# A change to a kernel

A Trainium2 kernel in raw Bass for eight cores. Each change is traced through the code before it is run; then its result is given, and at the end why.

## The reference

~~~python
import math
import jax, jax.numpy as jnp
from jax import lax
import numpy as np
D_MODEL = 2048
BATCH = 8
SEQ = 2048
DEPTH = 1
D_ATT = D_MODEL // 2
ATT_HEAD_DIM = 128
N_ATT_HEADS = D_ATT // ATT_HEAD_DIM
Q_BLOCK = 128
D_SSD = D_MODEL
SSD_HEAD_DIM = 64
N_SSD_HEADS = D_SSD // SSD_HEAD_DIM
SSD_GROUPS = 8
D_STATE = 128
CONV_K = 4
CHUNK = 128
D_XBC = D_SSD + 2 * SSD_GROUPS * D_STATE
D_MIX = D_ATT + D_SSD
PROJ_SIZES = (D_ATT, D_ATT, D_ATT, N_ATT_HEADS, D_ATT, D_SSD, D_XBC, N_SSD_HEADS)
D_PROJ = sum(PROJ_SIZES)
NORM_EPS = 1e-5
kernel_name = "fox_ssd_parallel_heads_deepnorm"
def _split_points(sizes):
    pts, acc = [], 0
    for s in sizes[:-1]:
        acc += s
        pts.append(acc)
    return pts
def layer_norm(v, g, b):
    vf = v.astype(jnp.float32)
    mu = jnp.mean(vf, axis=-1, keepdims=True)
    var = jnp.mean(jnp.square(vf - mu), axis=-1, keepdims=True)
    out = (vf - mu) * lax.rsqrt(var + NORM_EPS) * g.astype(jnp.float32) + b.astype(jnp.float32)
    return out.astype(v.dtype)
def fox_attention(q, k, v, log_f):
    b, l, h, d = q.shape
    nb = l // Q_BLOCK
    scale = 1.0 / math.sqrt(d)
    F = jnp.cumsum(log_f.astype(jnp.float32), axis=1)
    Fk = F.transpose(0, 2, 1)
    kf = k.astype(jnp.float32)
    vf = v.astype(jnp.float32)
    qb = q.astype(jnp.float32).reshape(b, nb, Q_BLOCK, h, d).transpose(1, 0, 2, 3, 4)
    Fq = Fk.reshape(b, h, nb, Q_BLOCK).transpose(2, 0, 1, 3)
    q_pos = jnp.arange(l).reshape(nb, Q_BLOCK)
    k_pos = jnp.arange(l)
    def block(args):
        qi, Fi, pos = args
        s = jnp.einsum('bqhd,bkhd->bhqk', qi, kf) * scale
        s = s + (Fi[..., :, None] - Fk[..., None, :])
        s = jnp.where(pos[:, None] >= k_pos[None, :], s, -jnp.inf)
        p = jax.nn.softmax(s, axis=-1)
        return jnp.einsum('bhqk,bkhd->bqhd', p, vf)
    out = lax.map(block, (qb, Fq, q_pos))
    return out.transpose(1, 0, 2, 3, 4).reshape(b, l, h * d)
def causal_depthwise_conv(u, w, bias):
    c = u.shape[-1]
    out = lax.conv_general_dilated(
        u, w[:, None, :].astype(u.dtype), window_strides=(1,), padding=[(CONV_K - 1, 0)],
        dimension_numbers=('NWC', 'WIO', 'NWC'), feature_group_count=c)
    return out + bias
def ssd_chunked(xs, dt, A, Bm, Cm):
    b, l, H, P = xs.shape
    G, N = Bm.shape[2], Bm.shape[3]
    r = H // G
    c = l // CHUNK
    X = xs.astype(jnp.float32).reshape(b, c, CHUNK, G, r, P)
    dtc = dt.reshape(b, c, CHUNK, G, r)
    Bc = Bm.astype(jnp.float32).reshape(b, c, CHUNK, G, N)
    Cc = Cm.astype(jnp.float32).reshape(b, c, CHUNK, G, N)
    a_cs = jnp.cumsum(dtc * A.reshape(G, r), axis=2)
    Xdt = X * dtc[..., None]
    a_t = a_cs.transpose(0, 1, 3, 4, 2)
    seg = a_t[..., :, None] - a_t[..., None, :]
    causal = jnp.tril(jnp.ones((CHUNK, CHUNK), dtype=bool))
    decay = jnp.exp(jnp.where(causal, seg, -jnp.inf))
    cb = jnp.einsum('bclgn,bcsgn->bcgls', Cc, Bc)
    m = cb[:, :, :, None] * decay
    y_diag = jnp.einsum('bcgrls,bcsgrp->bclgrp', m, Xdt)
    decay_end = jnp.exp(a_cs[:, :, -1:] - a_cs)
    states = jnp.einsum('bclgn,bclgr,bclgrp->bcgrpn', Bc, decay_end, Xdt)
    chunk_decay = jnp.exp(a_cs[:, :, -1])
    def step(carry, inp):
        st, dec = inp
        return carry * dec[..., None, None] + st, carry
    init = jnp.zeros((b, G, r, P, N), jnp.float32)
    _, prev = lax.scan(step, init, (states.transpose(1, 0, 2, 3, 4, 5), chunk_decay.transpose(1, 0, 2, 3)))
    prev = prev.transpose(1, 0, 2, 3, 4, 5)
    y_off = jnp.einsum('bclgn,bcgrpn,bclgr->bclgrp', Cc, prev, jnp.exp(a_cs))
    return (y_diag + y_off).reshape(b, l, H, P)
def gated_group_rmsnorm(y, z, w):
    b, l, d = y.shape
    u = (y.astype(jnp.float32) * jax.nn.silu(z.astype(jnp.float32))).reshape(b, l, SSD_GROUPS, d // SSD_GROUPS)
    u = u * lax.rsqrt(jnp.mean(jnp.square(u), axis=-1, keepdims=True) + NORM_EPS)
    return u.reshape(b, l, d) * w.astype(jnp.float32)
def hybrid_mixer(x, w_in, b_forget, conv_w, conv_b, dt_bias, a_log, d_skip, ssd_norm_w, w_out):
    b, l, _ = x.shape
    proj = x @ w_in
    q, k, v, f_logit, z_att, z_ssd, xbc, dt_raw = jnp.split(proj, _split_points(PROJ_SIZES), axis=-1)
    log_f = jax.nn.log_sigmoid(f_logit.astype(jnp.float32) + b_forget.astype(jnp.float32))
    att = fox_attention(q.reshape(b, l, N_ATT_HEADS, ATT_HEAD_DIM),
                        k.reshape(b, l, N_ATT_HEADS, ATT_HEAD_DIM),
                        v.reshape(b, l, N_ATT_HEADS, ATT_HEAD_DIM), log_f)
    att = att * jax.nn.silu(z_att.astype(jnp.float32))
    xbc = jax.nn.silu(causal_depthwise_conv(xbc, conv_w, conv_b))
    xs, Bm, Cm = jnp.split(xbc, [D_SSD, D_SSD + SSD_GROUPS * D_STATE], axis=-1)
    xs = xs.reshape(b, l, N_SSD_HEADS, SSD_HEAD_DIM)
    dt = jax.nn.softplus(dt_raw.astype(jnp.float32) + dt_bias.astype(jnp.float32))
    A = -jnp.exp(a_log.astype(jnp.float32))
    y = ssd_chunked(xs, dt, A, Bm.reshape(b, l, SSD_GROUPS, D_STATE), Cm.reshape(b, l, SSD_GROUPS, D_STATE))
    y = y + d_skip.astype(jnp.float32)[:, None] * xs.astype(jnp.float32)
    y = gated_group_rmsnorm(y.reshape(b, l, D_SSD), z_ssd, ssd_norm_w)
    mixed = jnp.concatenate([att, y], axis=-1).astype(x.dtype)
    return mixed @ w_out
def setup_inputs(seed: int = 0) -> dict:
    key = jax.random.key(seed)
    ks = jax.random.split(key, 12)
    beta = (8.0 * DEPTH) ** -0.25
    x = jax.random.normal(ks[0], (BATCH, SEQ, D_MODEL), jnp.float32)
    w_in = jax.random.normal(ks[1], (DEPTH, D_MODEL, D_PROJ), jnp.float32) * D_MODEL ** -0.5
    b_forget = 2.0 + 0.5 * jax.random.normal(ks[2], (DEPTH, N_ATT_HEADS), jnp.float32)
    conv_w = jax.random.normal(ks[3], (DEPTH, CONV_K, D_XBC), jnp.float32) * CONV_K ** -0.5
    conv_b = 0.02 * jax.random.normal(ks[4], (DEPTH, D_XBC), jnp.float32)
    dt0 = jnp.exp(jax.random.uniform(ks[5], (DEPTH, N_SSD_HEADS), jnp.float32,
                                     math.log(1e-3), math.log(1e-1)))
    dt_bias = dt0 + jnp.log(-jnp.expm1(-dt0))
    a_log = jnp.log(jax.random.uniform(ks[6], (DEPTH, N_SSD_HEADS), jnp.float32, 1.0, 16.0))
    d_skip = 1.0 + 0.1 * jax.random.normal(ks[7], (DEPTH, N_SSD_HEADS), jnp.float32)
    ssd_norm_w = 1.0 + 0.1 * jax.random.normal(ks[8], (DEPTH, D_SSD), jnp.float32)
    w_out = jax.random.normal(ks[9], (DEPTH, D_MIX, D_MODEL), jnp.float32) * (D_MIX ** -0.5) * beta
    ln_g = 1.0 + 0.1 * jax.random.normal(ks[10], (DEPTH, D_MODEL), jnp.float32)
    ln_b = 0.02 * jax.random.normal(ks[11], (DEPTH, D_MODEL), jnp.float32)
    return {"x": x, "w_in": w_in, "b_forget": b_forget, "conv_w": conv_w, "conv_b": conv_b,
            "dt_bias": dt_bias, "a_log": a_log, "d_skip": d_skip, "ssd_norm_w": ssd_norm_w,
            "w_out": w_out, "ln_g": ln_g, "ln_b": ln_b}
def reference(x, w_in, b_forget, conv_w, conv_b, dt_bias, a_log, d_skip, ssd_norm_w, w_out, ln_g, ln_b):
    alpha = (2.0 * DEPTH) ** 0.25
    for i in range(DEPTH):
        h = hybrid_mixer(x, w_in[i], b_forget[i], conv_w[i], conv_b[i], dt_bias[i], a_log[i],
                         d_skip[i], ssd_norm_w[i], w_out[i])
        x = layer_norm(alpha * x + h.astype(x.dtype), ln_g[i], ln_b[i])
    return x
~~~

## The kernel

This version passes the check below. Parts that the changes do not touch are left out, as marked.

~~~python
import math
import numpy as np
import ml_dtypes
import concourse.bass as bass
import concourse.mybir as mybir
from concourse.bass_utils import run_bass_kernel_spmd
F32 = mybir.dt.float32
BF16 = mybir.dt.bfloat16
I32 = mybir.dt.int32
AF = mybir.ActivationFunctionType
ALU = mybir.AluOpType
L = 2048
# ... lines 13 to 19 left out
ENGS = ("pe", "act", "dve", "pool", "sp")
# ... lines 21 to 27 left out
class Prog:
# ... lines 29 to 40 left out
    def _collect(self, eng, reads, writes):
# ... lines 42 to 53 left out
        for b in reads:
# ... lines 55 to 68 left out
    def _mark(self, tok, reads, writes):
        for b in reads:
# ... lines 71 to 75 left out
    def op(self, eng, fn, reads=(), writes=(), signal=True):
        self._sem(eng)
        ex = [b for b in reads if b.excl and b not in writes]
        if ex:
            writes = list(writes) + ex
        waits = self._collect(eng, reads, writes)
# ... lines 82 to 87 left out
        self._mark(tok, reads, writes)
# ... lines 89 to 91 left out
    def dma(self, eng, pairs, key, reads=(), writes=(), **kw):
        key = "d:" + key
        self._sem(key)
        waits = self._collect(eng, reads, writes)
        for i, (o, a) in enumerate(pairs):
            def fn(e, o=o, a=a):
                return e.dma_start(out=o, in_=a, **kw)
            self.ops[eng].append((waits if i == 0 else {}, fn, (key, 16)))
        self.cnt[key] += 16 * len(pairs)
        tok = (key, self.cnt[key])
        self.snap[tok] = dict(self.known[eng])
        self._mark(tok, reads, writes)
        self.nwaits += len(waits)
        return tok
# ... lines 106 to 117 left out
    def emit(self):
        nc = self.nc
        from contextlib import ExitStack
        with ExitStack() as st:
# ... lines 122 to 140 left out
            block.sync(run("sp"))
def inherit(news, olds):
    for n in news:
        for o in olds:
            for k, v in list(o.r.items()) + ([o.w] if o.w else []):
                if n.r.get(k, 0) < v:
                    n.r[k] = v
# ... lines 148 to 157 left out
    def alloc(self, shape, dtype, name="t"):
        esz = 2 if dtype == BF16 else 4
        nbytes = int(np.prod(shape[1:])) * esz
        off = (self.cur + 31) // 32 * 32
        self.offs[name] = off
        assert off + nbytes <= self.top, "SBUF overflow %s need %d at %d top %d" % (name, nbytes, off, self.top)
        self.cur = off + nbytes
        self.peak = max(self.peak, self.cur)
        self.n += 1
        return self.nc.alloc_sbuf_tensor_at("%s_%s%d" % (name, self.tag, self.n), list(shape), dtype, offset=off)
# ... lines 168 to 200 left out
CP_FIELDS = [("ident", 128), ("mask4", 512), ("ones", 512), ("selAneg", 1024),
             ("sel127", 128), ("prm3", 3), ("dskip", 32), ("normw", 2048), ("lng", 2048),
# ... lines 203 to 221 left out
def make_cpack(b_forget, conv_w, conv_b, dt_bias, a_log, d_skip, ssd_norm_w, ln_g, ln_b):
    offs, tot = cp_layout()
    cp = np.zeros((128, tot), np.float32)
    def put(name, arr):
        o, w = offs[name]
        cp[:, o:o + w] = arr
# ... lines 228 to 250 left out
    put("normw", np.tile(ssd_norm_w[None, :], (128, 1)))
# ... lines 252 to 257 left out
    return cp
# ... lines 259 to 270 left out
def build_program(dbg=False, phases=3):
# ... lines 272 to 281 left out
    mixs = nc.dram_tensor("mixs", [16, 128, 24, 128], BF16, kind="ExternalOutput" if dbg else "Internal").ap()
    b_mix = [[] for _ in range(16)]
    cbs_d = nc.dram_tensor("cbs_d", [2, 8, 512], BF16, kind="Internal").ap()
    b_cbsd = Buf("cbs_d")
    wob = nc.dram_tensor("wob", [128, 24, D], BF16, kind="Internal").ap()
    b_wob = [Buf("wob%d" % i) for i in range(24)]
    acs_d = nc.dram_tensor("acs_d", [8, 16, 4, 128], F32, kind="Internal").ap()
    b_acsd = Buf("acs_d")
# ... lines 290 to 293 left out
    def cp(name, a=0, b=None):
        o, w = coffs[name]
        if b is None:
            b = w
        return cpack[:, o + a:o + b]
    def MM(outap, lhsT, rhs, start, stop, reads, writes, signal=None):
        if signal is None:
            signal = stop
        return p.op("pe", lambda e: e.matmul(outap, lhsT, rhs, start=start, stop=stop), reads, writes, signal)
    def TR(outap, in_, ident, reads, writes, signal=True):
        return p.op("pe", lambda e: e.transpose(outap, in_, ident), reads, writes, signal)
    def ACT(outap, in_, func, reads, writes, bias=None, scale=1.0, accum=None):
# ... lines 306 to 312 left out
        return p.op("act", fn, reads, writes)
    def TT(eng, outap, in0, in1, op, reads, writes):
        return p.op(eng, lambda e: e.tensor_tensor(out=outap, in0=in0, in1=in1, op=op), reads, writes)
    def TS(eng, outap, in0, s1, s2, op0, op1, reads, writes):
# ... lines 317 to 320 left out
        return p.op(eng, fn, reads, writes)
    def STT(eng, outap, in0, scalar, in1, op0, op1, reads, writes):
        return p.op(eng, lambda e: e.scalar_tensor_tensor(out=outap, in0=in0, scalar=scalar, in1=in1,
                                                          op0=op0, op1=op1), reads, writes)
    def CPY(eng, outap, in_, reads, writes):
        if eng == "act":
            return p.op("act", lambda e: e.copy(out=outap, in_=in_), reads, writes)
        return p.op(eng, lambda e: e.tensor_copy(out=outap, in_=in_), reads, writes)
# ... lines 329 to 337 left out
    mask4_bf = mem.alloc([128, 512], BF16, "mask4")
# ... lines 339 to 342 left out
    b_const = Buf("const")
# ... lines 344 to 356 left out
    def SILU2(outap, psum_ap, reads, writes, in_view=None, tt_view=None):
        k = tti[0] % 2
        tti[0] += 1
        ACT(ttb[k][:, :], psum_ap, AF.Tanh, reads, [b_tt[k]], scale=0.5)
        tv = ttb[k][:, :] if tt_view is None else tt_view(ttb[k][:, :])
        pv = psum_ap if in_view is None else in_view(psum_ap)
        STT("dve", outap, tv, 1.0, pv, ALU.add, ALU.mult, [b_tt[k]] + list(reads), writes)
    p.dma("pool", [(ident_bf[:, :], cp("ident")), (mask4_bf[:, :], cp("mask4")), (ones_bf[:, :], cp("ones")),
                   ], "constbf", writes=[b_const])
    p.dma("sp", [(ident_f[:, :], cp("ident")), (ones_f[:, :], cp("ones", 0, 128)), (prm[:, 0:3], cp("prm3")),
                 (dskip[:, :], cp("dskip"))], "constf", writes=[b_const, b_prm])
    slab_i = [0]
    def load_slab(name):
# ... lines 370 to 374 left out
        p.dma("pool", [(dst, src)], "slab%d" % i, writes=[b_slab[i]])
# ... lines 376 to 379 left out
    for kc in range(16):
        p.dma("pool", [(xT_bf[:, :, kc, :], xTv[:, kc, :].rearrange("p (q w) -> p q w", q=4))], "xT%d" % kc,
# ... lines 382 to 392 left out
    b_q = [Buf("q%d" % i) for i in range(3)]; b_k = [Buf("k%d" % i) for i in range(3)]
# ... lines 394 to 400 left out
    def load_vz(hp):
        o, W = woffs["vz%d" % hp]
        src = wpack[:, o:o + 16 * W].rearrange("p (kc w) -> p kc w", w=W)
        p.dma("pool", [(vz_slab[:, :, :], src)], "vz", writes=[b_vz])
    def load_qk(h):
        o, W = woffs["qk%d" % h]
        src = wpack[:, o:o + 16 * W].rearrange("p (kc w) -> p kc w", w=W)
        p.dma("pool", [(slabs[h % 2][:, :, :], src)], "slab%d" % (h % 2), writes=[b_slab[h % 2]])
    def gen_vz(hp):
        vs = hp % 2
        for t in range(16):
# ... lines 412 to 421 left out
            STT("dve", gz[vs][:, t, :], ttb[k][:, 0:256], 1.0, banks[bk][:, 256:512], ALU.add, ALU.mult,
                [b_tt[k], bkb[bk]], [b_gz[vs]])
            yield
    def gen_qk(h):
        slab, bs = slabs[h % 2], b_slab[h % 2]
        hs = h % 3
        for j in range(2):
            for g4 in range(4):
# ... lines 430 to 435 left out
                if j == 0:
                    ACT(qT[hs][:, g4 * 512:(g4 + 1) * 512], banks[bk][:, :], AF.Copy, [bkb[bk]], [b_q[hs]],
                        scale=SCALE)
                else:
                    CPY("dve", kT[hs][:, g4 * 512:(g4 + 1) * 512], banks[bk][:, :], [bkb[bk]], [b_k[hs]])
# ... lines 441 to 459 left out
    p.dma("sp", [(s127[:, :], cp("sel127"))], "s127", writes=[b_s127])
    p.op("dve", lambda e: e.memset(vp[0][:, :, :, 128:130], 2.0), [], [b_vp[0]])
    load_vz(0)
    p.dma("pool", [(selA_bf[:, :, :].rearrange("p a b -> p (a b)"), cp("selAneg"))], "selA", writes=[b_const])
# ... lines 464 to 467 left out
    p.dma("sp", [(cbg_f[:, :], cpack[0:8, coffs["convbg"][0]:coffs["convbg"][0] + 512])], "cbg", writes=[b_cbg])
    CPY("dve", cbg_h[:, :], cbg_f[:, :], [b_cbg], [b_cbg])
    TT("dve", cbg_l[:, :], cbg_f[:, :], cbg_h[:, :], ALU.subtract, [b_cbg], [b_cbg])
    p.dma("sp", [(cbs_d[0], cbg_h[:, :]), (cbs_d[1], cbg_l[:, :])], "cbsd", reads=[b_cbg], writes=[b_cbsd])
    TS("dve", prm[:, 3:4], prm[:, 0:1], -1.0, None, ALU.mult, None, [b_const], [b_prm])
    ACT(prm[:, 5:6], prm[:, 2:3], AF.Exp, [b_prm], [b_prm])
    TS("dve", prm[:, 4:5], prm[:, 5:6], -1.0, None, ALU.mult, None, [b_prm], [b_prm])
    def split3(src, bsrc, dst, bdst):
        CPY("dve", dst[:, :], src[:, :], [bsrc], [bdst])
        TT("dve", r1[:, :], src[:, :], dst[:, :], ALU.subtract, [bsrc, bdst], [b_r1])
        CPY("dve", dst[32:64, :], r1[32:64, :], [b_r1], [bdst])
        CPY("dve", tmpb[64:96, :], r1[64:96, :], [b_r1], [b_tmpb])
        TT("dve", r1[64:96, :], r1[64:96, :], tmpb[64:96, :], ALU.subtract, [b_r1, b_tmpb], [b_r1])
# ... lines 481 to 502 left out
    p.op("dve", lambda e: e.tensor_tensor_scan(out=Gf[:, :], data0=ones_f[:, 0:1].to_broadcast([128, L]),
                                               data1=Gf[:, :], initial=0.0, op0=ALU.mult, op1=ALU.add),
         [b_G, b_const], [b_G])
# ... lines 506 to 508 left out
    for c in range(16):
        p.op("dve", lambda e, c=c: e.tensor_tensor_scan(
            out=acsT[:, c * 128:(c + 1) * 128], data0=ones_f[:, 0:1].to_broadcast([128, 128]),
            data1=dtA[:, c * 128:(c + 1) * 128], initial=0.0, op0=ALU.mult, op1=ALU.add), [b_dtA, b_const], [b_acs])
    p.dma("sp", [(acs_d[g].rearrange("c h l -> h c l"),
                  acsT[4 * g:4 * g + 4, :].rearrange("h (c l) -> h c l", c=16)) for g in range(8)],
          "acsd", reads=[b_acs], writes=[b_acsd])
    if phases >= 1:
        for _ in gen_vz(0):
            pass
        load_vz(1)
    for t in range(16):
        TR(banks[2][:, t * 8:(t + 1) * 8], Gf[0:8, t * 128:(t + 1) * 128], ident_f[0:8, 0:8],
           [b_G, b_const], [bkb[2]], signal=(t == 15))
    for (src, bsrc, bk) in ((dtT, b_dtT, 3), (acsT, b_acs, 4), (dtA, b_dtA, 5)):
        for c in range(16):
            TR(banks[bk][:, c * 32:(c + 1) * 32], src[0:32, c * 128:(c + 1) * 128], ident_f[0:32, 0:32],
               [bsrc, b_const], [bkb[bk]], signal=(c == 15))
# ... lines 527 to 531 left out
    for g in range(1, 4):
        TT("dve", G_off[:, g - 1, 0:4 * g, :], G_tok[:, 0:4 * g, :],
           g_r[:, g - 1, :].unsqueeze(1).to_broadcast([128, 4 * g, 8]), ALU.subtract,
           [b_Gtok, b_dG], [b_Gtok])
        TT("dve", dG[:, 4 * g - 4:4 * g, :], G_tok[:, 4 * g:4 * g + 4, :],
           g_r[:, g - 1, :].unsqueeze(1).to_broadcast([128, 4, 8]), ALU.subtract,
# ... lines 538 to 543 left out
    for c in range(16):
        MM(banks[6][:, c * 32:(c + 1) * 32], ones_f[:, :], dtA_tok[:, c, :], c == 0, c == 15,
           [b_atok, b_const], [bkb[6]])
    ACT(fl(cd_bc), banks[6][:, :], AF.Exp, [bkb[6]], [b_ssdc])
    ACT(fl(ea_tok), fl(a_tok), AF.Exp, [b_atok], [b_ssdc])
    TT("dve", fl(dtde), banks[6][:, :], fl(a_tok), ALU.subtract, [bkb[6], b_atok], [b_ssdc])
    ACT(fl(dtde), fl(dtde), AF.Exp, [b_ssdc], [b_ssdc])
    TT("dve", fl(dtde), fl(dtde), fl(dt_tok), ALU.mult, [b_ssdc], [b_ssdc])
    for tbl in (dt_tok, dtde, ea_tok):
        TS("dve", fl(tbl), fl(tbl), 0.5, None, ALU.mult, None, [b_ssdc], [b_ssdc])
    TS("dve", dskip[:, :], dskip[:, :], 0.5, None, ALU.mult, None, [b_const], [b_const])
    TS("dve", fl(nb_tok), fl(dt_tok), 1e-18, None, ALU.max, None, [b_ssdc], [b_ssdc])
    ACT(fl(nb_tok), fl(nb_tok), AF.Ln, [b_ssdc], [b_ssdc])
    TT("dve", fl(nb_tok), fl(nb_tok), fl(a_tok), ALU.subtract, [b_ssdc, b_atok], [b_ssdc])
    if phases >= 1:
        for _ in gen_qk(0):
            pass
# ... lines 561 to 564 left out
    if phases >= 1:
# ... lines 566 to 578 left out
        inherit(b_q[1:] + b_k[1:] + b_gz[1:] + b_vp[1:] + b_P + b_acc + b_rv + b_atg + b_att, m1_bufs)
        for _ in gen_qk(1):
            pass
# ... lines 582 to 584 left out
        in_att = [False]
        offs_of.update(att_offs)
        o = offs_of
        RA = Mem(nc, o["Fst"], o["gz0"])
        RB = Mem(nc, o["gz0"], o["vz_slab"])
        RC = Mem(nc, o["vz_slab"], m1)
        RD1 = Mem(nc, m1, o["qT2"])
        RE = Mem(nc, o["qT2"], o["gz1"])
        RD2 = Mem(nc, o["gz1"], mem.top)
        for r_ in (RA, RB, RC, RD1, RE, RD2):
            r_.offs = offs_of
            r_.tag = "r"
        for i in (2, 3):
            slabs.append(RC.alloc([128, 16, 256], BF16, "slab%d" % i))
            b_slab.append(Buf("slab%d" % i))
        uT = RB.alloc([128, 4, 515], BF16, "uT")
        dg = [RB.alloc([128, 16, 128], BF16, "dg0"), RD1.alloc([128, 16, 128], BF16, "dg1")]
        cbst = [RB.alloc([128, 512], BF16, "cbst0"), RD1.alloc([128, 512], BF16, "cbst1")]
        BT = [RB.alloc([128, 512], BF16, "BT%d" % i) for i in range(2)]
        CT = [RB.alloc([128, 512], BF16, "CT%d" % i) for i in range(2)]
# ... lines 605 to 620 stand in the diff
        uf = [RD2.alloc([128, 256], F32, "uf%d" % i) for i in range(6)]
        cb_bf = [RA.alloc([128, 128], BF16, "cb_bf%d" % i) for i in range(2)]
        dec_bf = [RA.alloc([128, 512], BF16, "dec%d" % i) for i in range(2)]
        MT_bf = [RA.alloc([128, 512], BF16, "MT%d" % i) for i in range(2)]
        Xdd = [RA.alloc([128, 256], BF16, "Xdd%d" % i) for i in range(2)]
        xd = [RA.alloc([128, 256], F32, "xd%d" % i) for i in range(2)]
        t1 = [RA.alloc([128, 256], F32, "t1%d" % i) for i in range(2)]
        t2 = [RA.alloc([128, 256], F32, "t2%d" % i) for i in range(2)]
        carry = RA.alloc([128, 256], F32, "carry")
        prev_bf = RA.alloc([128, 256], BF16, "prev_bf")
        b_nmr = Buf("nmr")
        def bufs(n, k):
            return [Buf("%s%d" % (n, i)) for i in range(k)]
# ... lines 634 to 640 stand in the diff
        b_junk = Buf("junk")
        def load_seq(k):
            g, kind = k // 3, k % 3
            if g > 7:
                return
            o, W = woffs[("bc%d", "xs%d", "z%d")[kind] % g]
            src = wpack[:, o:o + 16 * W].rearrange("p (kc w) -> p kc w", w=W)
            p.dma("pool", [(slabs[k % 4][:, :, :], src)], "slab%d" % (k % 4), writes=[b_slab[k % 4]])
        def load_dg(g):
            if g < 8:
                p.dma("pool", [(dg[g % 2][:, :, :].rearrange("p a b -> p (a b)"), convdg[g])], "dg%d" % (g % 2),
                      writes=[b_dg[g % 2]])
        def load_small(g):
            if g < 8:
                p.dma("sp", [(cbst[g % 2][0:2, :], cbs_d[:, g, :])], "cbst%d" % (g % 2), reads=[b_cbsd],
                      writes=[b_cbst[g % 2]])
                p.dma("sp", [(normw[g % 2][:, :], cp("normw", g * 256, (g + 1) * 256))], "normw%d" % (g % 2),
                      writes=[b_normw[g % 2]])
        def load_w(kb0, kb1):
            for kb in range(kb0, kb1):
                dst = w_bf[:, kb, :] if kb < 16 else w_ex[:, kb - 16, :]
                wr = [b_w[kb]] + (b_xT[kb // 4] if kb < 16 else [])
# ... lines 663 to 674 stand in the diff
            return ap2d.rearrange("p (a b) -> p a b", a=4)
        abank = [0]
        A_BANKS = [2, 3, 6, 7]
        pending = []
        def nextA():
            if in_att[0]:
                return nextP()
            abank[0] += 1
            return A_BANKS[abank[0] % len(A_BANKS)]
        def gen_A(Q):
            g, q = Q // 4, Q % 4
            s, par = g % 2, Q % 2
            if q == 0:
                p.op("dve", lambda e: e.memset(uT[:, :, 0:3], 0.0), [], b_uT)
            else:
                CPY("dve", uT[:, :, 0:3], uT[:, :, 512:515], [], b_uT)
            if q == 0 and g > 0:
                pending.append(lambda: load_seq(3 * g + 3))
            sbc, sxs, sz = 3 * g, 3 * g + 1, 3 * g + 2
            def proj(j):
# ... lines 695 to 704 left out
            def conv_fm(j):
# ... lines 706 to 710 left out
                MM(banks[bk][:, :], cbst[s][:, j * 128:(j + 1) * 128], ones_bf[:, :], False, True,
                   [b_cbst[s], b_const], [bkb[bk]])
                SILU2(dst[:, :], banks[bk][:, :], [bkb[bk]], [bd])
                yield 1.1
            def conv_tok(j):
                bk = nextA()
                MM(banks[bk][:, :].rearrange("p (a b) -> p a b", a=4), ones_bf[:, 0:128],
                   cbst[s][:, j * 128:(j + 1) * 128].unsqueeze(1).to_broadcast([128, 4, 128]), True, False,
                   [b_const, b_cbst[s]], [bkb[bk]], signal=False)
# ... lines 720 to 728 left out
            def tr_B():
                bk = nextA()
                bv = banks[bk].bitcast(BF16)
                for cc in range(4):
                    TR(bv[:, cc * 128:(cc + 1) * 128], BT[par][:, cc * 128:(cc + 1) * 128], ident_bf[:, :],
                       [b_BT[par], b_const], [bkb[bk]], signal=(cc == 3))
# ... lines 735 to 753 left out
                pending.append(lambda: load_seq(3 * g + 4))
            yield from conv_fm(2)
            yield from proj(0)
            yield from conv_fm(3)
            yield from proj(1)
            if q == 3:
                pending.append(lambda: load_seq(3 * g + 5))
            yield from tr_B()
            yield from conv_tok(0)
            yield from conv_tok(1)
            yield -1
            yield from z_unit(0)
            yield from z_unit(1)
            if g == 7:
                if q < 3:
                    pending.append(lambda: load_w(4 * q, 4 * q + 4))
                else:
                    load_w(12, 16)
        def idx(n):
            g, c = n // 16, n % 16
            return g, c, (n // 4) % 2, n % 4, n % 2
# ... lines 775 to 781 stand in the diff
                ACT(dec_bf[i2][:, hl * 128:(hl + 1) * 128], abc[i3][:, hl * 128:(hl + 1) * 128], AF.Exp,
                    [b_abc[i3], b_ssdc], [b_dec[i2]], bias=nb_tok[:, c, 4 * g + hl:4 * g + hl + 1])
        def front_mid(n):
            g, c, par, cq, i2 = idx(n)
            hs4 = slice(4 * g, 4 * g + 4)
            TT("dve", MT_bf[i2][:, :].rearrange("p (a b) -> p a b", a=4),
               dec_bf[i2][:, :].rearrange("p (a b) -> p a b", a=4),
               cb_bf[i2][:, :].unsqueeze(1).to_broadcast([128, 4, 128]), ALU.mult,
               [b_dec[i2], b_cb[i2]], [b_MT[i2]])
            TT("pool", v4(Xdd[i2][:, :]), v4(xs_tok[par][:, cq, :]), bc4(dtde[:, c, hs4]), ALU.mult,
               [b_xs[par], b_ssdc], [b_Xdd[i2]])
            TT("pool", v4(xd[i2][:, :]), v4(xs_tok[par][:, cq, :]), bc4(dskip[:, hs4]), ALU.mult,
               [b_xs[par], b_const], [b_xd[i2]])
        def back_pe(n):
            g, c, par, cq, i2 = idx(n)
            ck = slice(cq * 128, (cq + 1) * 128)
            for hl in range(4):
                MM(banks[1][:, hl * 64:(hl + 1) * 64], MT_bf[i2][:, hl * 128:(hl + 1) * 128],
                   xs_tok[par][:, cq, hl * 64:(hl + 1) * 64], hl == 0, hl == 3 and c == 0,
                   [b_MT[i2], b_xs[par]], [bkb[1]], signal=(hl == 3 and c == 0))
            if c < 15:
                MM(banks[5][:, 0:256], B_tok[par][:, cq, :], Xdd[i2][:, :], True, True,
                   [b_Btok[par], b_Xdd[i2]], [bkb[5]])
            if c > 0:
                MM(banks[1][:, 256:512], CT[par][:, ck], prev_bf[:, :], False, True,
                   [b_CT[par], b_prev], [bkb[1]])
        def back_ew(n):
            g, c, par, cq, i2 = idx(n)
            hs4 = slice(4 * g, 4 * g + 4)
            if 0 < c < 15:
                TT("dve", v4(carry[:, :]), v4(carry[:, :]), bc4(cd_bc[:, c, hs4]), ALU.mult, [b_ssdc], [b_carry])
            if c == 0:
                TS("dve", carry[:, :], banks[5][:, 0:256], 0.5, None, ALU.mult, None, [bkb[5]], [b_carry])
            elif c < 15:
                STT("dve", carry[:, :], banks[5][:, 0:256], 0.5, carry[:, :], ALU.mult, ALU.add,
                    [bkb[5]], [b_carry])
            if c < 15:
                CPY("act", prev_bf[:, :], carry[:, :], [b_carry], [b_prev])
            if c > 0:
                TT("dve", v4(t1[i2][:, :]), v4(banks[1][:, 256:512]), bc4(ea_tok[:, c, hs4]), ALU.mult,
                   [bkb[1], b_ssdc], [b_t1[i2]])
                TT("dve", t2[i2][:, :], t1[i2][:, :], banks[1][:, 0:256], ALU.add,
                   [b_t1[i2], bkb[1]], [b_t2[i2]])
                TT("pool", t2[i2][:, :], t2[i2][:, :], xd[i2][:, :], ALU.add, [b_xd[i2]], [b_t2[i2]])
            else:
                TT("dve", t2[i2][:, :], xd[i2][:, :], banks[1][:, 0:256], ALU.add,
                   [b_xd[i2], bkb[1]], [b_t2[i2]])
            TT("pool", uf[n % 6][:, :], t2[i2][:, :], gz_tok[par][:, cq, :], ALU.mult, [b_t2[i2], b_gzt[par]],
               [b_uf[n % 6]])
        def post_sq(n):
            i2, i8 = n % 2, n % 8
            ACT(junk[:, :], uf[n % 6][:, :], AF.Square, [b_uf[n % 6]], [b_junk, b_ss[i8]], scale=1.0 / 16.0,
                accum=ss[:, i8:i8 + 1])
        def post_rs(n0, k):
            i8 = n0 % 8
            x, y, w = ss[:, i8:i8 + k], rstd[:, i8:i8 + k], nrw[:, 0:k]
            bs, br = b_ss[i8:i8 + k], b_rstd[i8:i8 + k]
            TS("dve", x, x, 4.0 * EPS, None, ALU.add, None, [], bs)
            TS("dve", y.bitcast(I32), x.bitcast(I32), 1, None, ALU.logical_shift_right, None, bs, br)
            TS("dve", y.bitcast(I32), y.bitcast(I32), -1.0, 1597463007.0, ALU.mult, ALU.add, [], br)
            for _ in range(3):
                STT("dve", w, y, -0.5, y, ALU.mult, ALU.mult, br, [b_nrw])
                STT("dve", w, w, 1.0, x, ALU.mult, ALU.mult, bs, [b_nrw])
                STT("dve", y, w, 1.5, y, ALU.add, ALU.mult, [b_nrw], br)
        def post_yn(n):
            g, c, par, cq, i2 = idx(n)
            i8 = n % 8
            STT("dve", yn_bf[i2][:, :], uf[n % 6][:, :], rstd[:, i8:i8 + 1], normw[g % 2][:, :], ALU.mult, ALU.mult,
                [b_uf[n % 6], b_rstd[i8], b_normw[g % 2]], [b_yn[i2]])
        def post_tr(n):
            g, c, par, cq, i2 = idx(n)
            xbv = banks[4].bitcast(BF16)
            for j in range(2):
                TR(xbv[:, j * 128:(j + 1) * 128], yn_bf[i2][:, j * 128:(j + 1) * 128], ident_bf[:, :],
                   [b_yn[i2], b_const], [bkb[4]], signal=(j == 1))
            CPY("act" if n % 2 else "dve", ysm[i2][:, :, :].rearrange("p a b -> p (a b)"), xbv[:, 0:256],
                [bkb[4]], [b_ysm[i2]])
            bm = Buf("mix")
            mix_toks.append(p.dma("sp", [(mixs[c, :, 8 + 2 * g:10 + 2 * g, :], ysm[i2][:, :, :])],
                                  "ysm%d" % i2, reads=[b_ysm[i2]], writes=[bm]))
            b_mix[c].append(bm)
# ... lines 863 to 875 left out
        ssd_bufs = (b_cbst + b_BT + b_CT + b_Btok + b_xs + b_gzt + b_abc + b_cb + b_dec
                    + b_MT + b_Xdd + b_xd + b_t1 + b_t2 + [b_carry, b_prev])
# ... lines 878 to 881 left out
        early_b = b_uT + b_dg[0:1] + b_cbst[0:1] + b_BT + b_CT + b_Btok + b_xs + b_gzt
        mb = [at("slab0", [128, 24, 128], BF16, "mb0"), at("slab2", [128, 24, 128], BF16, "mb1")]
        xt = [at("slab1", [128, D], F32, "xt0"), at("slab3", [128, D], F32, "xt1")]
        b_mb = bufs("mb", 3); b_xt = bufs("xt", 3)
        inherit([b_mb[0]], [b_slab[0]]); inherit([b_mb[1]], [b_slab[2]])
        lng = at("uT", [128, D], F32, "lng")
        b_lng = Buf("lng"); b_lnb = Buf("lnb"); b_st = bufs("st", 2); b_mv = bufs("mv", 2); b_sc2 = bufs("sc2", 2)
        late = {}
        def alloc_late():
# ... lines 891 to 893 left out
            inherit([b_lnb, b_xt[2], b_mb[2]], ssd_bufs)
        def load_mb(t):
            if t < 16:
                p.dma("sp", [(mb[t % 3][:, :, :].rearrange("p k t -> p (k t)"), mixs[t].rearrange("p k t -> p (k t)"))],
                      "mb%d" % (t % 3), reads=b_mix[t], writes=[b_mb[t % 3]])
        def load_x(t):
            if t < 16:
                p.dma("sp", [(xt[t % 3][:, :], x_tok[t * 128:(t + 1) * 128, :])], "xt%d" % (t % 3),
                      writes=[b_xt[t % 3]])
        def wv(kb, n):
            return w_bf[:, kb, n * 512:(n + 1) * 512] if kb < 16 else w_ex[:, kb - 16, n * 512:(n + 1) * 512]
        def gen_out():
            for t in range(16):
                ms = t % 3
                r = xt[ms] if ms < len(xt) else None
                if t == 0:
                    inherit([b_xt[0]], [b_slab[1]]); inherit([b_xt[1]], [b_slab[3]])
                    inherit([b_lng], b_uT + b_dg[0:1])
                    load_x(0)
                    p.dma("sp", [(lng[:, :], cp("lng"))], "lng", writes=[b_lng])
# ... lines 914 to 917 left out
                def mm(n, kb, start, stop):
                    MM(banks[bk4[n]][:, :], mb[ms][:, kb, :], wv(kb, n), start, stop, [b_mb[ms], b_w[kb]],
                       [bkb[bk4[n]]])
                def evac(n):
                    rr = xt[ms][:, n * 512:(n + 1) * 512]
                    STT("dve", rr, rr, ALPHA, banks[bk4[n]][:, :], ALU.mult, ALU.add, [bkb[bk4[n]]], [b_xt[ms]])
                    p.op("dve", lambda e, n=n, rr=rr, sc=sc: e.bn_stats(out=st6[sc][:, n, :], in_=rr), [b_xt[ms]], [b_st[sc]])
# ... lines 925 to 935 left out
                        yield 0.9
                else:
                    for n in range(4):
                        for kb in range(24):
                            mm(n, kb, kb == 0, kb == 23)
                            if kb % 6 == 5 and kb < 23:
                                yield 1.3
                        evac(n)
                        yield 1.3
                if t == 0:
                    while "lnb" not in late:
                        yield 0.0
                    p.dma("sp", [(late["lnb"][:, :], cp("lnb"))], "lnb", writes=[b_lnb])
                load_mb(t + 2)
                load_x(t + 2)
                r = xt[ms]
                p.op("dve", lambda e, sc=sc: e.bn_aggr(out=mv[sc][:, :], in_=st6[sc][:, :, :].rearrange("p a b -> p (a b)")),
                     [b_st[sc]], [b_mv[sc]])
                TS("dve", sc2[sc][:, 0:1], mv[sc][:, 1:2], EPS, None, ALU.add, None, [b_mv[sc]], [b_sc2[sc]])
                ACT(sc2[sc][:, 0:1], sc2[sc][:, 0:1], AF.Sqrt, [b_sc2[sc]], [b_sc2[sc]])
# ... lines 956 to 964 stand in the diff
                        STT("dve", r[:, cs], r[:, cs], sc2[sc][:, 0:1], late["lnb"][:, cs], ALU.mult, ALU.add,
                            [b_sc2[sc], b_lnb], [b_pc[i]])
                    else:
                        TS("dve", nmr[:, 0:1], mv[sc][:, 0:1], sc2[sc][:, 0:1], -1.0, ALU.mult, ALU.mult,
                           [b_mv[sc], b_sc2[sc]], [b_nmr])
                        ACT(r[:, cs], r[:, cs], AF.Identity, [b_nmr, b_sc2[sc], b_xt[ms]], [b_pc[i]],
                            bias=nmr[:, 0:1], scale=sc2[sc][:, 0:1])
                        TT("pool", r[:, cs], r[:, cs], lng[:, cs], ALU.mult, [b_lng], [b_pc[i]])
                        TT("pool", r[:, cs], r[:, cs], late["lnb"][:, cs], ALU.add, [b_lnb], [b_pc[i]])
                    out_toks.append(p.dma("sp", [(out[t * 128:(t + 1) * 128, cs], r[:, cs])], "rr%d%d" % (ms, i),
                                          reads=[b_pc[i]]))
                inherit([b_xt[ms]], b_pc)
        steps = [(h, g, kb) for h in range(8) for g in range(4) for kb in range(4 * g + 4)]
        trq = []
        def S_mm(i):
            h, g, kb = steps[i]
            hs = h % 3
            sb = 2 + (i % 2)
            j = kb - 4 * g
            c0 = j * 128 if j > 0 else 0
# ... lines 985 to 987 left out
            MM(banks[sb][:, c0:512], kT[hs][:, kb * 128:(kb + 1) * 128], qT[hs][:, q0:q0 + n],
               True, not diag, [b_k[hs], b_q[hs]], [bkb[sb]], signal=not diag)
            if diag:
                MM(banks[sb][:, c0:512], selA_bf[:, h, :], Fst[:, q0:q0 + n],
                   False, False, [b_const, b_F], [bkb[sb]], signal=False)
                MM(banks[sb][:, c0:c0 + 128], ident_bf[:, :], mask4_bf[:, 0:128],
                   False, True, [b_const], [bkb[sb]], signal=True)
# ... lines 995 to 1019 left out
        def O_fin(h, g):
            s = g % 2
            vs, hl = (h // 2) % 2, h % 2
            for hf in range(2):
                dst = acc[s][:, 2 * hf:2 * hf + 2, 0:129]
                src = banks[6 + hf][:, :].rearrange("p (a b) -> p a b", a=2)[:, :, 0:129]
                if g > 0:
                    TT("dve", dst, src, dst, ALU.add, [bkb[6 + hf], b_acc[s]], [b_acc[s]])
# ... lines 1028 to 1034 left out
        def O_tr(h, g):
# ... lines 1036 to 1039 left out
            for qb in range(4):
                TR(bv[:, qb * 128:(qb + 1) * 128], atg[s][:, qb, :], ident_bf[:, :], [b_atg[s], b_const], [bkb[bk]],
                   signal=(qb == 3))
            CPY("act", attst[a3][:, :], bv[:, 0:512], [bkb[bk]], [b_att[a3]])
            bm = Buf("mix")
            mix_toks.append(p.dma("sp", [(mixs[4 * g:4 * g + 4, :, h, :].rearrange("t p w -> p t w"),
                                          attst[a3][:, :].rearrange("p (t w) -> p t w", t=4))], "att%d" % a3,
                                  reads=[b_att[a3]], writes=[bm]))
            for t in range(4 * g, 4 * g + 4):
                b_mix[t].append(bm)
        gen = None
        done = 0
        in_att[0] = True
        A_COST = 26.8
        S_mm(0)
        for i, (h, g, kb) in enumerate(steps):
            i_pair = i % 80
            if i_pair == 0:
                hp = h // 2
                gen = gen_pair(hp + 1) if hp < 3 else None
                done = 0
# ... lines 1061 to 1073 stand in the diff
                    state.update(gen=gen_A(0), spent=0.0)
            if i % 10 == 0 and i < 240:
                kb_ = i // 10
                p.dma("pool", [(wob[:, kb_, :], w_v[:, kb_, :])], "wob%d" % kb_, writes=[b_wob[kb_]])
            if i >= 240 and i % 80 in (8, 24, 56):
                load_seq({8: 1, 24: 2, 56: 3}[i % 80])
            E_act(i)
            if i_pair == 79 and gen is not None:
                for _ in gen:
                    pass
            if i + 1 < len(steps):
                S_mm(i + 1)
            if hp == 3 and i_pair >= 12:
                run_A(A_COST * (i_pair - 11) / 66)
            if gen is not None:
                while done < (i_pair + 1) * 128 // 80:
                    done += 1
                    next(gen, None)
            PV_mm(i)
            if kb == 4 * g - 1:
                O_off(h, g)
            if kb == 4 * g + 3:
                O_fin(h, g)
                trq.append((i + 3, h, g))
            if trq and trq[0][0] <= i:
                _, h2, g2 = trq.pop(0)
                O_tr(h2, g2)
        for _, h2, g2 in trq:
            O_tr(h2, g2)
# ... lines 1103 to 1115 stand in the diff
                if Q + 1 < 32:
                    state.update(gen=gen_A(Q + 1), spent=0.0, mark=False)
                elif phases >= 3:
                    state.update(gen=gen_out(), spent=0.0, mark=True)
            if n == 128:
                alloc_late()
                A_BANKS.extend([0, 5])
            if n % 16 == 6 and n < 112:
                load_dg(n // 16 + 1)
# ... lines 1125 to 1131 stand in the diff
            base = state["spent"] if n > 124 else A_COST * cq / 4
            if n < 128:
                back_pe(n)
                if n + 1 < 128:
# ... lines 1136 to 1157 stand in the diff
        A_BANKS.extend([1, 4])
        run_A(1e9)
    p.wait_all("sp", out_toks + mix_toks)
    p.emit()
    return nc, p, mem
_CACHE = {}
def kernel(x, w_in, b_forget, conv_w, conv_b, dt_bias, a_log, d_skip, ssd_norm_w, w_out, ln_g, ln_b):
    x = np.asarray(x, np.float32)
    wpack = make_wpack(np.asarray(w_in, np.float32)[0])
    cpack = make_cpack(np.asarray(b_forget, np.float32)[0], np.asarray(conv_w, np.float32)[0],
                       np.asarray(conv_b, np.float32)[0], np.asarray(dt_bias, np.float32)[0],
                       np.asarray(a_log, np.float32)[0], np.asarray(d_skip, np.float32)[0],
                       np.asarray(ssd_norm_w, np.float32)[0], np.asarray(ln_g, np.float32)[0],
                       np.asarray(ln_b, np.float32)[0])
    wo = np.ascontiguousarray(np.asarray(w_out, np.float32)[0])
    cdg = make_convdg(np.asarray(conv_w, np.float32)[0])
    nc, _, _ = build_program()
    in_maps = []
    for b in range(NCORES):
        in_maps.append({"x_tok": np.ascontiguousarray(x[b]), "xT": np.ascontiguousarray(x[b].T),
# ... lines 1178 to 1180 left out
~~~

## The check

Each version is built for the chip and then run in the instruction-level simulator with its race detector on. The run must end, and the outputs must be finite and agree with the reference within bounds. A version can fail by a data race, a semaphore race, a deadlock, NaN or inf, wrong values, a read of memory that it has not written, or a refusal by the build. The simulator fills memory that was never written with NaN and refuses most reads of bytes that still belong to an earlier tile.

## Change 1, to the kernel above

~~~diff
--- before.py
+++ after.py
@@ -605,16 +605,16 @@
         B_tok = [RB.alloc([128, 4, 128], BF16, "B_tok%d" % i) for i in range(2)]
         xs_tok = [RB.alloc([128, 4, 256], BF16, "xs_tok%d" % i) for i in range(2)]
         gz_tok = [RB.alloc([128, 4, 256], BF16, "gz_tok%d" % i) for i in range(2)]
-        abc = [RE.alloc([128, 512], F32, "abc%d" % i) for i in range(3)]
-        normw = [RE.alloc([128, 256], F32, "normw0"), RD1.alloc([128, 256], F32, "normw1")]
-        junk = RE.alloc([128, 256], BF16, "junk")
-        ss = RE.alloc([128, 8], F32, "ss")
-        rstd = RE.alloc([128, 8], F32, "rstd")
-        nrw = RE.alloc([128, 8], F32, "nrw")
-        st6 = [RE.alloc([128, 4, 6], F32, "st6%d" % i) for i in range(2)]
-        mv = [RE.alloc([128, 2], F32, "mv%d" % i) for i in range(2)]
-        sc2 = [RE.alloc([128, 2], F32, "sc2%d" % i) for i in range(2)]
-        nmr = RE.alloc([128, 2], F32, "nmr")
+        abc = [RE.alloc([128, 512], F32, "abc%d" % i) for i in range(4)]
+        normw = [RA.alloc([128, 256], F32, "normw0"), RD1.alloc([128, 256], F32, "normw1")]
+        junk = RA.alloc([128, 256], BF16, "junk")
+        ss = RA.alloc([128, 8], F32, "ss")
+        rstd = RA.alloc([128, 8], F32, "rstd")
+        nrw = RA.alloc([128, 8], F32, "nrw")
+        st6 = [RA.alloc([128, 4, 6], F32, "st6%d" % i) for i in range(2)]
+        mv = [RA.alloc([128, 2], F32, "mv%d" % i) for i in range(2)]
+        sc2 = [RA.alloc([128, 2], F32, "sc2%d" % i) for i in range(2)]
+        nmr = RA.alloc([128, 2], F32, "nmr")
         yn_bf = [RD1.alloc([128, 256], BF16, "yn%d" % i) for i in range(2)]
         ysm = [RD1.alloc([128, 2, 128], BF16, "ysm%d" % i) for i in range(2)]
         w_ex = RD2.alloc([128, 8, D], BF16, "w_ex")
@@ -634,7 +634,7 @@
         b_uT = bufs("uT", 4); b_dg = bufs("dg", 2); b_cbst = bufs("cbst", 2)
         b_BT = bufs("BT", 2); b_CT = bufs("CT", 2); b_Btok = bufs("Btok", 2)
         b_xs = bufs("xs", 2); b_gzt = bufs("gzt", 2)
-        b_abc = bufs("abc", 3); b_normw = bufs("normw", 2); b_cb = bufs("cb", 2); b_dec = bufs("dec", 2)
+        b_abc = bufs("abc", 4); b_normw = bufs("normw", 2); b_cb = bufs("cb", 2); b_dec = bufs("dec", 2)
         b_MT = bufs("MT", 2); b_Xdd = bufs("Xdd", 2); b_xd = bufs("xd", 2); b_t1 = bufs("t1", 2)
         b_t2 = bufs("t2", 2); b_uf = bufs("uf", 6); b_carry = Buf("carry"); b_prev = Buf("prev")
         b_yn = bufs("yn", 2); b_ysm = bufs("ysm", 2); b_ss = bufs("ss", 8); b_rstd = bufs("rstd", 8); b_nrw = Buf("nrw")
@@ -663,12 +663,12 @@
                 p.dma("sp", [(dst, wob[:, kb, :])], "w%d" % kb, reads=[b_wob[kb]], writes=wr)
         def load_abc(i):
             if i < 128:
-                p.dma("sp", [(abc[i % 3][:, :], acs_d[i // 16, i % 16].rearrange("h l -> (h l)")
-                              .unsqueeze(0).to_broadcast([128, 512]))], "abc%d" % (i % 3),
-                      reads=[b_acsd], writes=[b_abc[i % 3]])
+                p.dma("sp", [(abc[i % 4][:, :], acs_d[i // 16, i % 16].rearrange("h l -> (h l)")
+                              .unsqueeze(0).to_broadcast([128, 512]))], "abc%d" % (i % 4),
+                      reads=[b_acsd], writes=[b_abc[i % 4]])
         def mask_abc(i):
             if i < 128:
-                TT("pool", abc[i % 3][:, :], abc[i % 3][:, :], mask4_bf[:, :], ALU.add, [b_const], [b_abc[i % 3]])
+                TT("pool", abc[i % 4][:, :], abc[i % 4][:, :], mask4_bf[:, :], ALU.add, [b_const], [b_abc[i % 4]])
         def bc4(ap2d):
             return ap2d.unsqueeze(2).to_broadcast([128, 4, 64])
         def v4(ap2d):
@@ -775,7 +775,7 @@
         def front(n):
             g, c, par, cq, i2 = idx(n)
             ck = slice(cq * 128, (cq + 1) * 128)
-            i3 = n % 3
+            i3 = n % 4
             MM(banks[0][:, 0:128], BT[par][:, ck], CT[par][:, ck], True, True, [b_BT[par], b_CT[par]], [bkb[0]])
             ACT(cb_bf[i2][:, :], banks[0][:, 0:128], AF.Copy, [bkb[0]], [b_cb[i2]], scale=0.25)
             for hl in range(4):
@@ -956,9 +956,10 @@
                 p.op("dve", lambda e, sc=sc: e.reciprocal(out=sc2[sc][:, 0:1], in_=sc2[sc][:, 0:1]), [b_sc2[sc]],
                      [b_sc2[sc]])
                 b_pc = [Buf("pc%d" % i) for i in range(4)]
-                for i in range(4):
+                inherit(b_pc, [b_xt[ms]])
+                for i in ((3, 0, 1, 2) if t == 15 else (0, 1, 2, 3)):
                     cs = slice(i * 512, (i + 1) * 512)
-                    b_pc[i].w = b_xt[ms].w
+                    pass
                     if i < 3 or t < 15:
                         STT("dve", r[:, cs], r[:, cs], mv[sc][:, 0:1], lng[:, cs], ALU.subtract, ALU.mult,
                             [b_mv[sc], b_lng, b_xt[ms]], [b_pc[i]])
@@ -1061,13 +1062,12 @@
                 if hp == 3:
                     inherit(early_b, [b_gz[0], b_vp[0]])
                     inherit(b_slab[2:4], [b_vz])
-                    inherit(b_abc + b_normw[0:1] + [b_junk, b_nrw, b_nmr] + b_ss + b_rstd + b_st + b_mv + b_sc2,
-                            [b_q[2], b_k[2]])
+                    inherit(b_abc, [b_q[2], b_k[2]])
                     load_seq(0)
                     load_dg(0)
                     p.op("dve", lambda e: e.memset(cbst[0][:, :], 0.0), [], [b_cbst[0]])
-                    load_small(0)
-                    for k_ in range(3):
+                    p.dma("sp", [(cbst[0][0:2, :], cbs_d[:, 0, :])], "cbst0", reads=[b_cbsd], writes=[b_cbst[0]])
+                    for k_ in range(4):
                         load_abc(k_)
                     mask_abc(0)
                     mask_abc(1)
@@ -1103,13 +1103,15 @@
         att_bufs = ([b_F, b_Gtok, b_const] + b_q + b_k + b_gz + b_vp + b_P + b_acc + b_rv + b_atg + b_att)
         in_att[0] = False
         inherit(b_dg[1:] + b_cbst[1:] + b_normw[1:] + b_yn + b_ysm + b_w[16:24] + b_uf + b_cb + b_dec + b_MT + b_Xdd
-                + b_xd + b_t1 + b_t2 + [b_carry, b_prev], att_bufs)
+                + b_xd + b_t1 + b_t2 + [b_carry, b_prev] + b_normw[0:1] + [b_junk, b_nrw, b_nmr] + b_ss + b_rstd + b_st + b_mv
+                + b_sc2, att_bufs)
+        p.dma("sp", [(normw[0][:, :], cp("normw", 0, 256))], "normw0", writes=[b_normw[0]])
         p.op("dve", lambda e: e.memset(cbst[1][:, :], 0.0), [], [b_cbst[1]])
         front(0)
         front_mid(0)
         A_COST = 26.8
         LAG = 5
-        for n in range(128 + LAG):
+        for n in range(128 + LAG + 1):
             Q, cq = n // 4, n % 4
             if cq == 0 and n <= 124:
                 run_A(1e9)
@@ -1125,7 +1127,7 @@
                 load_small(n // 16 + 1)
                 if n // 16 == 6:
                     load_w(16, 24)
-            if n == 118 and phases >= 3:
+            if n == 121 and phases >= 3:
                 load_mb(0)
             jobs = pending[:]
             del pending[:]
@@ -1136,22 +1138,22 @@
                     if (n + 1) % 4 == 0:
                         run_A(0, need_mark=True)
                     front(n + 1)
-                load_abc(n + 3)
+                load_abc(n + 4)
                 mask_abc(n + 2)
                 back_ew(n)
-            if n >= LAG:
+            if LAG <= n < 128 + LAG:
                 post_yn(n - LAG)
             run_A(base + A_COST / 8)
-            if n < 128:
-                post_sq(n)
+            if 0 < n <= 128:
+                post_sq(n - 1)
             if n + 1 < 128:
                 front_mid(n + 1)
             for job in jobs:
                 job()
-            if n >= LAG:
-                post_tr(n - LAG)
+            if n > LAG:
+                post_tr(n - LAG - 1)
             run_A(base + A_COST / 4)
-            if cq == 0 and n > 0:
+            if cq == 0 and 0 < n <= 128:
                 post_rs(n - 4, 4)
         for job in pending:
             job()
~~~

### Trace

1. Hunks in the diff's order.
 - Allocations: `abc` goes from 3 to 4 tiles in RE. `normw0`, `junk`, `ss`, `rstd`, `nrw`, `st6`, `mv`, `sc2` and `nmr` move from RE to the front of RA.
 - `b_abc` gets 4 entries, and `load_abc`, `mask_abc` and `front` use modulo 4.
 - Output tail: `inherit(b_pc, [b_xt[ms]])` replaces the copy of `.w`. Tile 15 visits piece 3 first.
 - hp == 3 start: fewer bufs inherit from q2/k2, `load_small(0)` becomes the cbst load alone, and 4 abc loads are issued.
 - After attention: the moved bufs inherit `att_bufs`, and `normw[0]` is loaded there. The loop gets one more trip.
 - `load_mb(0)` moves from n = 118 to 121.
 - `load_abc(n + 4)`; `post_sq` one trip later; `post_tr` one trip later; bounds on `post_yn`, `post_sq` and `post_rs`.

2. RE space. The old RE content was 3·2048 = 6144, normw 1024 (7168), junk 512 (7680), three 32-byte tiles (7776), two st6 of 96 (7968), mv and sc2 in four 32-byte slots (8096), nmr 8 (8104). The new content is 4·2048 = 8192. RE runs from `qT2` to `gz1`. The declarations are left out, but `qT[hs]` is written over columns 0..2047 as a matmul operand, and `kT[hs]` likewise, so two bf16 tiles give 2·4096 = 8192. Offsets from `alloc` are multiples of 32, so no padding appears. The assertion is `off + nbytes <= self.top`, and equality passes. The fit is exact if kT2 lies between qT2 and gz1, as the old inheritance from `[b_q[2], b_k[2]]` and the old 8104 bytes both indicate.

3. RA space. The moved tiles end at 1960, so `cb_bf0` starts at 1984. The old RA content is 512 + 2048 + 2048 + 1024 + 2048 + 2048 + 2048 + 1024 + 512 = 13312, and the new end is 15296. RA's size comes from left-out declarations. Fst alone takes at least 2048 columns of a matmul operand. If q0, q1, k0 and k1 are also there, that adds 16384 and leaves room. The total cannot be formed from printed lines.

4. Does anything moved into RA get touched while attention still uses RA? `gen_A` runs in hp == 3 and uses uT, dg, cbst, BT, CT, B_tok, xs_tok, gz_tok and tt, none of which moved. `junk`, `ss`, `rstd` and `nrw` are used only by the `post_*` functions, `normw` only by them and its own loads, and `st6`, `mv`, `sc2` and `nmr` only by `gen_out`; `post_*` and `gen_out` start in the later loop. The inheritance from `att_bufs` covers b_F, b_q, b_k and the rest and comes before the new normw DMA. Closed.

5. Is normw0 written before its first read? The DMA `"normw0"` has `writes=[b_normw[0]]`, and `post_yn(0)` at n = 5 lists `b_normw[g % 2]` as a read. `load_small(1)` at n = 6 writes normw1. `load_small(2)` at n = 22 writes normw0; its last group-0 reader is `post_yn(15)` at n = 20, and the DMA waits for it. The shared semaphore therefore never has two DMAs in flight. `cbst[0]` keeps its memset then DMA, ordered by `b_cbst[0]`.

6. abc ring. Loads 0..3 are issued at hp == 3 and masks 0 and 1 follow. At n = 0, `front(1)` reads abc[1], `load_abc(4)` writes abc[0] after `front(0)` read it, and `mask_abc(2)` handles abc[2]. At n = 50, `front(51)` reads slot 3, `load_abc(54)` writes slot 2, which `front(50)` read one trip earlier, and `mask_abc(52)` handles slot 0, loaded at n = 48. At n = 123 the last load is 127, and at n = 125 the last mask is 127. The write waits for the ACT readers recorded in `b_abc`. Semaphore `abc3` is new and used by one slot. The region's earlier users are q2 and k2; the last head there is h = 5, in hp = 2. Closed.

7. Statistics. `post_sq(n - 1)` at n = 1 reads uf[0], written by `back_ew(0)`. At n = 4, `post_sq(3)` precedes `post_rs(0, 4)` in the same trip, so all four columns exist. `post_yn(0)` follows at n = 5. At n = 8, `post_yn(3)` reads rstd[3], then `post_rs(4, 4)` writes columns 4..7. At n = 128, `post_sq(127)` precedes `post_rs(124, 4)`. `post_yn(124..127)` come at n = 129..132. The old call `post_rs(128, 4)` at n = 132 had no consumer and is cut by the bound.

8. uf ring of 6: chunk m is written at m, squared at m+1, read by `post_yn` at m+5 and overwritten by `back_ew(m+6)`. Closed. yn ring of 2: chunk m is written at m+5. At m+6, `post_yn(m+1)` uses the other slot, then `post_tr(m)` reads. At m+7 the slot is rewritten, waiting on the PE read. `post_tr(127)` falls at n = 133, and `range(134)` reaches it.

9. Is mixs complete when read? The read list is `b_mix[t]` at call time, so a missing token would be an unordered DRAM access. Tile t needs `post_tr(112 + t)`, now at n = 118 + t. `load_mb(0)` at 118 would come before it in that trip, but the diff sets 121. `gen_out` is created at n = 124, so a load of tile 1 there follows n = 119. Tile 2 needs n = 120, and t = 0 cannot finish before `alloc_late` at 128. Tiles cost about 16·1.3 = 20.8 against 6.7 of budget per trip, so only about three tiles are issued by n = 133. `load_mb(3)` needs 121, `load_mb(4)` 122 and `load_mb(5)` 123. Everything later follows the loop. Closed.

10. Bank 4 is still only `post_tr`'s inside the loop; `A_BANKS.extend([1, 4])` comes after trip 133. Bank 0 is added at n = 128, after `front(127)` in trip 126, and bank 5 after `back_pe(126)`. Closed.

11. Late tiles. Lines 891-893, which place lnb, xt2 and mb2, are left out, and `ssd_bufs` does not include junk, ss, st6 or normw. Could one now lie over them? A tile of 8192 bytes placed at the name `cb_bf0` follows that name to its new offset, ending 1984 + 8192 = 10176 from RA's start, inside bufs that `ssd_bufs` lists. If it were placed at the name `Fst`, it would overlap live scratch. RE could not have held lnb or xt2 before, since st6, mv and sc2 lived there. The other 14336 bytes (8192 + 6144) match BT to gz_tok in RB, which are unmoved. The printed lines show no overlap; a residual risk remains.

12. Output tail. `inherit` copies both `o.r` and `o.w` into `n.r`, so the first write to each `b_pc[i]` waits on all of xt's accessors, which is at least the old ordering. Every first toucher of a piece also lists `b_xt[ms]` as a read. For t = 15, piece 3 is done first: `nmr` is written on DVE from mv and sc2, ACT reads it through `b_nmr`, and two Pool ops follow through `b_pc[3]`. Pieces are disjoint columns. The Pool operands are in SBUF, and the Trainium skill's PSUM page bars Pool only from PSUM. The final `inherit([b_xt[ms]], b_pc)` keeps the store readers for the next load.

13. Weighing. The riskiest new access is the relocated scratch in RA, closed by the extended `inherit(..., att_bufs)` and by its first use in the later loop. Next is the mixs read with the extra lag, closed by `if n == 121`. RA's capacity and the late placement rest on left-out lines, and nothing printed contradicts them. The forecast is a pass.

Verdict before the run: it passes the check (chance of passing: 86 in 100).

### Result

The version passed the check. It also gave the right result on a Trainium2 chip.

## Why change 1 passed

A near version produced NaN or inf:

~~~text
NonfiniteError: mixs has 32768 nan elements, 8.333333333333332%
~~~

From that version to this one:

~~~diff
--- before.py
+++ after.py
@@ -1128,5 +1128,5 @@
                 if n // 16 == 6:
                     load_w(16, 24)
-            if n == 118 and phases >= 3:
+            if n == 121 and phases >= 3:
                 load_mb(0)
             jobs = pending[:]
@@ -1154,5 +1154,5 @@
                 post_tr(n - LAG - 1)
             run_A(base + A_COST / 4)
-            if cq == 0 and n > 0:
+            if cq == 0 and 0 < n <= 128:
                 post_rs(n - 4, 4)
         for job in pending:
~~~

It could most easily have broken at the output phase's first read of `mixs`. `post_tr(n - LAG - 1)` now issues the store for chunk 112, the last piece of tile 0, in trip 112 + 5 + 1 = 118. `load_mb(0)` stands earlier in the loop body than `post_tr`, and its `reads=b_mix[t]` is the token list as it stands at the call. At `if n == 118` that list lacks chunk 112's token, so the load waits for nothing that writes blocks 22 and 23.

The near version's message fits: one `post_tr` store covers 128·2·128 = 32768 elements, and 32768 of the tile's 128·24·128 = 393216 is 8.333 %, two of 24 blocks. The message names `mixs` but not the instruction, so `load_mb(0)` is the likely reader.

`if n == 121` puts the load three trips after the store is recorded. Before the change, `post_tr(n - LAG)` stored chunk 112 in trip 117, which made 118 safe. The bound `0 < n <= 128` only removes `post_rs(128, 4)`, which has no consumer.

The rule comes from the code: a token dependency covers only stores recorded before the load is issued. The Trainium skill's DMA page agrees that only a wait on the first DMA's completion semaphore orders a dependent DMA.

The trace in hindsight. The forecast was right. Step 9 decided it: chunk 112 + t is stored at n = 118 + t, and a load at 118 "would come before it in that trip". The near version's NaN count confirms this for t = 0.

The sums 8104, 8192, 1960, 13312, 15296 and 14336 all recount.

Steps 2 and 3 rested on left-out declarations for the sizes of RE and RA; the successful build settles that both fit. Step 11 guessed where the late tiles lie, and step 9's "only about three tiles" was an estimate over a partly left-out tile 0 path; the pass shows no fault from either in the simulator, and the chip run gave the right result.

To carry over. When a pipeline stage that stores to DRAM is moved a trip later, recompute the trip of the last store each later load needs, and check that the load is issued after it in program order, since this dependency list holds only stores already recorded.
